# Hybrid attention layer with dilated and full branches, gating and norms

A Trainium2 kernel in raw Bass, and a series of changes to it. Each change is traced through the code, then its result is given.

The program normalises the input rows, transposes them on TensorE, and splits both activations and weights into a high and a low float32r part, so that each projection product is three accumulated matmuls. Weight chunks arrive through three raw slots. ScalarE (`highs`) and GpSimd (`lows`) turn each half chunk into a slot of a four-deep ring, and TensorE projects one step per half. Dilated and full attention heads are interleaved with these steps by slot number, with masks and minima on VectorE and exponentials on ScalarE, and their results are gated, merged and projected onto the residual. The engines run separate instruction streams, and cumulative semaphore counts such as `hi_ready`, `lo_ready`, `projected` and `proj_taken` order every buffer between them.

## The inputs

The reference program's inputs, by name, type and shape:

~~~text
x: float32 [1, 512, 1024]
norm_g: float32 [1, 1024]
w_in: float32 [1, 1024, 6656]
b_merge: float32 [1, 2048]
w_pa: float32 [1, 256, 1024]
w_pb: float32 [1, 512, 1024]
w_out: float32 [1, 1024, 1024]
final_g: float32 [1024]
~~~

## The kernel

This version passes the check below. Parts that the changes do not touch are left out, as marked.

~~~python
from contextlib import ExitStack
import concourse.bass as bass
from concourse import mybir
import numpy as np
F32 = mybir.dt.float32
F32R = mybir.dt.float32r
I32 = mybir.dt.int32
ALU = mybir.AluOpType
ACT = mybir.ActivationFunctionType
AX = mybir.AxisListType
P = 128
SEQ = 512
D = 1024
TT = SEQ // P
KT_D = D // P
HD = 64
HU = 4
UW = HU * HD
EPS = 1e-6
BIG = 1e32
BAND, QUAD, HEX, FULL = range(4)
UNITS = [BAND, QUAD, HEX, FULL, FULL]
NU = len(UNITS)
NH = NU * HU
NDIL = 3
DIL = [1, 4, 16]
C_A = NDIL * 3 * UW
C_ZA = C_A
C_B = C_ZA + UW
C_ZB = C_B + 3 * 2 * UW
C_RA = C_ZB + 2 * UW
C_RB = C_RA + D
def slopes(n):
    return [float(np.float32(2.0 ** (-8.0 * (i + 1) / n))) for i in range(n)]
SLOPE = slopes(NDIL * HU) + slopes(2 * HU)
CHUNKS = []
# ... lines 37 to 41 left out
NZ0 = 2 * 3 * NU
NR0 = NZ0 + 6
ND = D // P
for j in range(ND // 2):
    CHUNKS += [("ra", C_RA + 256 * j), ("rb", C_RB + 256 * j), ("y", 256 * j)]
NS = 2 * len(CHUNKS)
OUT_AT = len(CHUNKS) - 3
LOADS = [("w", c) for c in range(OUT_AT)] + [("out", 0), ("out", 1)] + \
        [("w", c) for c in range(OUT_AT, len(CHUNKS))] + [("out", 2), ("out", 3)]
NRAW = 3
WARM = 14
NRING = 4
LOAD_OF = {item: n for n, item in enumerate(LOADS)}
def step_kind(n):
    return CHUNKS[n // 2][0]
def pbank(n):
    return n % 2
def puse(n):
    return sum(1 for m in range(n) if m % 2 == n % 2 and step_kind(m) != "y")
def ysteps(n):
    return sum(1 for m in range(n) if step_kind(m) == "y")
def fills(kind):
    if kind == FULL:
        return [(0, P * (i + 1), [(i, 0, 0, P * (i + 1))]) for i in range(TT)]
    if kind == BAND:
        return [(P, 512, [(0, P, 0, P), (1, 256, 0, 256)]),
                (0, 512, [(2, 0, P, 256), (3, 256, 2 * P, 256)])]
    return [(0, 512, [(i, P * i, P * i, P) for i in range(TT)])]
def prow(kind):
    if kind == FULL:
        return [(P * i * (i + 1) // 2, P * (i + 1)) for i in range(TT)]
    if kind == BAND:
        return [(P, P), (256, 256), (512, 256), (768, 256)]
    return [(P * i, P) for i in range(TT)]
def pfill(kind, f):
    if kind == FULL:
        return P * f * (f + 1) // 2
    return 512 * f
def blocks(kind):
    out = []
    for i, (at, n) in enumerate(prow(kind)):
        for b in range(n // P):
            kt = b if kind == FULL else (i - n // P + 1 + b if kind == BAND else i)
            out.append((i, kt, at + P * b))
    return out
def minima(kind):
    if kind == FULL:
        return [(i, 1, i) for i in range(TT)]
    if kind == BAND:
        return [(0, 1, 0), (1, 1, 0), (2, 2, 1)]
    return [(0, TT, 0)]
class Head:
    pass
HEADS = []
# ... lines 96 to 103 left out
    _s, _m, _t = _s + len(x.fills), _m + len(x.minima), _t + x.tfills
    HEADS.append(x)
def scores_slot(h):
    return 6 * (h // HU + 1) + h % HU
SCORES = {scores_slot(h): h for h in range(NH)}
TURNS = {scores_slot(h) + 1: h for h in range(NH)}
VALUES = {scores_slot(h) + 2: h for h in range(NH)}
MISC = []
COEF = scores_slot(NDIL * HU - 1) + 3
MISC += [(COEF + 2 + 3 * c + g, "a", (c, g)) for c in range(2) for g in range(NDIL)]
MISC += [(NZ0 + 3 + c, "b", c) for c in range(4)]
MISC.sort(key=lambda m: m[0])
GATED_A = {NZ0 + 2: 0, NZ0 + 3: 1}
GATED_B = {NZ0 + 3 + c: c for c in range(4)}
GATED = [("a", 0), ("a", 1), ("b", 0), ("b", 1), ("b", 2), ("b", 3)]
assert COEF + 7 < NZ0 + 2
def gated_in(slot):
    return [n for n, (w, c) in enumerate(GATED)
            if (GATED_A if w == "a" else GATED_B).get(slot) == c]
def hybrid_layer_program(nc, x, norm_g, w_in, b_merge, w_pa, w_pb, w_out, final_g, out):
    stats_dram = nc.dram_tensor("stats_by_position", (SEQ, NDIL * 8), F32, kind="Internal").ap()
    top = ExitStack()
    with top:
        def sb(name, shape, dt, stack=top):
            return stack.enter_context(nc.sbuf_tensor(name, shape, dt))
        def sem(name):
            return top.enter_context(nc.semaphore(name))
# ... lines 131 to 136 left out
        d_full = sb("d_full", [P, 512], F32)
        d_band = sb("d_band", [P, 512], F32)
        d_quad = sb("d_quad", [P, P], F32)
        d_hex = sb("d_hex", [P, P], F32)
        ident = sb("ident", [P, P], F32)
        vecs = sb("vecs", [24, P], F32)
        gb = sb("gb", [P, 24], F32)
        hbias = sb("hbias", [P, 16], F32)
        ss = sb("ss", [P, 16], F32)
        unread = sb("unread", [P, 1], F32)
        var = sb("var", [P, 8], F32)
        rvar = sb("rvar", [P, 8], F32)
        rstd = sb("rstd", [P, 8], F32)
        hstack = ExitStack()
        hT_hi = sb("hT_hi", [P, KT_D, SEQ], F32R, hstack)
        hT_lo = sb("hT_lo", [P, KT_D, SEQ], F32R, hstack)
        xstack = ExitStack()
        xs = sb("xs", [P, TT, D], F32, xstack)
        squares = sb("squares", [P, TT, D], F32, xstack)
# ... lines 156 to 189 left out
        ps = top.enter_context(nc.psum_tensor("ps", [P, 8, 512], F32))
        def ybank(n):
            return SB if ysteps(n) % 2 == 0 else TB
        SB, TB, PVB, MB = 2, 4, 6, 7
        OUT_BANKS = [6, 7, 0, 1, 2, 3, 4, 5]
        x_in = [sem(f"x_in{i}") for i in range(TT)]
        vec_in = sem("vec_in")
        fg_in = sem("fg_in")
        raw_in = [sem(f"raw_in{i}") for i in range(NRAW)]
        const_step = sem("const_step")
        consts_ready = sem("consts_ready")
        squared = sem("squared")
        act_chain = sem("act_chain")
        dve_chain = sem("dve_chain")
        var_ready = sem("var_ready")
        rstd_ready = sem("rstd_ready")
        x_scaled = sem("x_scaled")
        vecs_turned = sem("vecs_turned")
        gb_ready = sem("gb_ready")
        x_turned = sem("x_turned")
        hT_hi_ready = sem("hT_hi_ready")
# ... lines 211 to 245 left out
        out_rstd = sem("out_rstd")
        out_done = sem("out_done")
        stored = [sem(f"stored{i}") for i in range(2)]
        w_in_t = w_in.rearrange("(k p) c -> p k c", p=P)
        w_pa_t = w_pa.rearrange("(k p) c -> p k c", p=P)
        w_pb_t = w_pb.rearrange("(k p) c -> p k c", p=P)
        w_out_t = w_out.rearrange("(k p) c -> p k c", p=P)
        x_t = x.rearrange("b (n p) d -> p (b n) d", p=P)
        out_t = out.rearrange("b (n p) d -> p (b n) d", p=P)
        def raw_waits(item):
            n = LOAD_OF[item]
            count = 0
            for m in range(n % NRAW, n + 1, NRAW):
                k, c = LOADS[m]
                count += 32 if k == "w" and CHUNKS[c][0] == "y" else 16
            return raw_in[n % NRAW], count
        def halves_before(n):
            return (2 * sum(1 for k, _ in LOADS[:n + 1] if k == "w"),
                    2 * sum(1 for k, _ in LOADS[:n + 1] if k == "out"))
        def raw_half(n):
            slot = LOAD_OF[("w", n // 2)] % NRAW
            kt = 6 if step_kind(n) == "y" else KT_D
            return raw[:, slot, 0:kt * 256].rearrange("p (k c) -> p k c", k=kt)[:, :, P * (n % 2):P * (n % 2) + P], kt
        def ring(t, n, kt):
            return t[:, n % NRING, 0:kt * P].rearrange("p (k c) -> p k c", k=kt)
        def raw_out(k):
            return raw[:, LOAD_OF[("out", k // 2)] % NRAW, D * (k % 2):D * (k % 2) + D]
        def wo(part, k):
            a, b = (wo_a_hi, wo_b_hi) if part == "hi" else (wo_a_lo, wo_b_lo)
            return a[:, k, :] if k < 5 else b[:, k - 5, :]
        def pair_ring(t, n):
            at = n // 2 * 2 % NRING
            return t[:, at:at + 2, :]
        def rows_of(kind, t, i):
            if kind in (QUAD, HEX):
                return t.rearrange("p (i r) -> p r i", r=TT)[:, i, :]
            return t[:, P * i:P * i + P]
        def residue_order(kind, t):
            return t if kind in (BAND, FULL) else t.rearrange("p (i r) -> p r i", r=TT)
        def residue_major(kind, t):
            return t if kind in (BAND, FULL) else t.rearrange("p (r i) -> p r i", r=TT)
        def nmin(h, i, n=1):
            if h.unit < NDIL:
                return stats[:, i:i + n, 8 * h.unit + h.local]
            return fmin[:, h.n - NDIL * HU, i:i + n]
        def psum_den(h, i):
            if h.unit < NDIL:
                return stats[:, i, 8 * h.unit + HU + h.local:8 * h.unit + HU + h.local + 1]
            return fsum[:, h.n - NDIL * HU, i:i + 1]
        def turn_taken_wait(eng, fill):
            eng.wait_ge(turn_taken[fill % 2], fill // 2 + 1)
        def proj_taken_wait(eng, n):
            eng.wait_ge(proj_taken[pbank(n)], puse(n) + 1)
        block = top.enter_context(nc.Block())
        @block.sync
        def _(sp):
            for i in range(TT):
                sp.dma_start(xs[:, i, :], x_t[:, i, :]).then_inc(x_in[i], 16)
            for n, (k, c) in enumerate(LOADS):
                if n >= NRAW:
                    ring_n, out_n = halves_before(n - NRAW)
                    sp.wait_ge(hi_ready, ring_n)
                    sp.wait_ge(lo_ready, ring_n)
                    if out_n:
                        sp.wait_ge(wo_hi_ready, out_n)
                        sp.wait_ge(wo_lo_ready, out_n)
                slot, s = raw[:, n % NRAW, :], raw_in[n % NRAW]
                if k == "out":
                    sp.dma_start(slot.rearrange("p (k c) -> p k c", k=2), w_out_t[:, 2 * c:2 * c + 2, :]).then_inc(s, 16)
                elif CHUNKS[c][0] == "y":
                    at = CHUNKS[c][1]
                    dst = slot[:, 0:6 * 256].rearrange("p (k c) -> p k c", k=6)
                    sp.dma_start(dst[:, 0:2, :], w_pa_t[:, :, at:at + 256]).then_inc(s, 16)
                    sp.dma_start(dst[:, 2:6, :], w_pb_t[:, :, at:at + 256]).then_inc(s, 16)
                else:
                    at = CHUNKS[c][1]
                    sp.dma_start(slot.rearrange("p (k c) -> p k c", k=KT_D), w_in_t[:, :, at:at + 256]).then_inc(s, 16)
                if n == 3:
                    sp.dma_start(fg[:, :], final_g.partition_broadcast(P)).then_inc(fg_in, 16)
            sp.wait_ge(projected, NS - 2)
            for i in range(2):
                sp.dma_start(res[:, i, :], x_t[:, i, :]).then_inc(res_in[i], 16)
            for i in range(TT):
                sp.wait_ge(out_done, i + 1)
                sp.dma_start(out_t[:, i, :], res[:, i % 2, :]).then_inc(stored[i % 2], 16)
                if i + 2 < TT:
                    sp.wait_ge(stored[i % 2], 16)
                    sp.dma_start(res[:, i % 2, :], x_t[:, i + 2, :]).then_inc(res_in[i % 2], 16)
            for i in range(2):
                sp.wait_ge(stored[i], 32)
        @block.gpsimd
        def _(pool):
            steps = [0]
            def link(ins):
                ins.then_inc(const_step, 1)
                steps[0] += 1
                pool.wait_ge(const_step, steps[0])
            link(nc.gpsimd.memset(ident[:], 0.0))
            nc.gpsimd.affine_select(out=ident[:], in_=ident[:], compare_op=ALU.not_equal, fill=1.0, base=0,
                                    pattern=[[-1, P]], channel_multiplier=1).then_inc(consts_ready, 1)
            pool.wait_ge(consts_ready, 1)
            def lows(n):
                pool.wait_ge(hi_ready, n + 1)
                s, count = raw_waits(("w", n // 2))
                pool.wait_ge(s, count)
                if n >= NRING:
                    pool.wait_ge(projected, n - 2)
                src, kt = raw_half(n)
                nc.gpsimd.tensor_tensor(ring(w_lo, n, kt), src, ring(w_hi, n, kt).bitcast(F32),
                                        ALU.subtract).then_inc(lo_ready, 1)
            link(nc.gpsimd.iota(d_full[:], [[-1, 512]], base=384, channel_multiplier=1,
                                allow_small_or_imprecise_dtypes=True))
            link(nc.gpsimd.affine_select(out=d_full[:], in_=d_full[:], compare_op=ALU.is_ge, fill=BIG, base=384,
                                         pattern=[[-1, 512]], channel_multiplier=1))
            band = d_band[:].rearrange("p (a c) -> p a c", a=2)
            link(nc.gpsimd.iota(band, [[0, 2], [-1, 256]], base=P, channel_multiplier=1,
                                allow_small_or_imprecise_dtypes=True))
            link(nc.gpsimd.affine_select(out=band, in_=band, compare_op=ALU.is_ge, fill=BIG, base=P,
                                         pattern=[[0, 2], [-1, 256]], channel_multiplier=1))
            link(nc.gpsimd.affine_select(out=band, in_=band, compare_op=ALU.is_ge, fill=BIG, base=0,
                                         pattern=[[0, 2], [1, 256]], channel_multiplier=-1))
            link(nc.gpsimd.iota(d_quad[:], [[-4, P]], base=0, channel_multiplier=4,
                                allow_small_or_imprecise_dtypes=True))
            link(nc.gpsimd.affine_select(out=d_quad[:], in_=d_quad[:], compare_op=ALU.is_ge, fill=BIG, base=0,
                                         pattern=[[-1, P]], channel_multiplier=1))
            nc.gpsimd.iota(d_hex[:].bitcast(I32), [[-1, P]], base=0, channel_multiplier=1).then_inc(consts_ready, 1)
            pool.wait_ge(consts_ready, 2)
            for n in range(NS):
                lows(n)
        @block.tensor
        def _(pe):
            pe.wait_ge(consts_ready, 1)
            for _ in range(WARM):
                pe.matmul(ps[:, 0, 0:P], ident[:, :], ident[:, :], start=True, stop=True)
            pe.wait_ge(vec_in, 32)
            pe.transpose(ps[:, 7, 0:24], vecs[:, :], ident[0:24, 0:24]).then_inc(vecs_turned, 1)
            for i in range(TT):
                pe.wait_ge(x_scaled, i + 1)
                if i == 0:
                    pe.wait_ge(gb_ready, 1)
                for k in range(KT_D):
                    last = pe.transpose(ps[:, k, P * i:P * i + P], xs[:, i, P * k:P * k + P], ident[:, :])
                last.then_inc(x_turned, 1)
            def weights_wait(n):
                pe.wait_ge(hi_ready, n + 1)
                pe.wait_ge(lo_ready, n + 1)
            def term(out, k, kts, wh, wl, hh, hl):
                pe.matmul(out, wh, hh, start=(k == 0), stop=False)
                pe.matmul(out, wh, hl, start=False, stop=False)
                return pe.matmul(out, wl, hh, start=False, stop=(k == kts - 1))
            def step_pieces(n):
                kind = step_kind(n)
                def start():
                    weights_wait(n)
# ... lines 400 to 412 left out
                def column_tile(k):
                    if n < 2:
                        pe.wait_ge(hT_lo_ready, max(k, n) + 1)
                    last = term(ps[:, pbank(n), :], k, KT_D, ring(w_hi, n, KT_D)[:, k, :],
                                ring(w_lo, n, KT_D)[:, k, :], hT_hi[:, k, :], hT_lo[:, k, :])
                    if k == KT_D - 1:
                        last.then_inc(projected, 1)
                def value_rows(i, ks):
                    kind_u = UNITS[n // 6]
                    t = 2 * (n % 2) + i
                    for k in ks:
                        hh, hl = (rows_of(kind_u, h[:, k, :], t) for h in (hT_hi, hT_lo))
                        wh, wl = (pair_ring(w, n)[:, :, P * k:P * k + P] for w in (w_hi, w_lo))
                        o = ps[:, pbank(n), UW * i:UW * i + UW].rearrange("p (j c) -> p j c", j=2)
                        pe.matmul(o, hh, wh, start=(k == 0), stop=False)
                        pe.matmul(o, hl, wh, start=False, stop=False)
                        last = pe.matmul(o, hh, wl, start=False, stop=(k == KT_D - 1))
                    if i == 1 and ks[-1] == KT_D - 1:
                        last.then_inc(projected, 1)
                def branches(ks):
                    for k in ks:
                        b = k >= 2
                        last = term(ps[:, ybank(n) + b, :], k - 2 * b, 4 if b else 2, ring(w_hi, n, 6)[:, k, :],
                                    ring(w_lo, n, 6)[:, k, :], gat_hi[:, k, :], gat_lo[:, k, :])
                    if ks[-1] == 5:
                        last.then_inc(projected, 1)
# ... lines 439 to 460 left out
            def scores(h, f):
# ... lines 462 to 465 left out
                K, Q = (t[h.part:h.part + HD, u % 2, h.pair, :] for t in (KTs, QTs))
# ... lines 467 to 473 left out
            def turns(h, f):
                for f in [f]:
                    if h.t0 + f >= 2:
                        turn_taken_wait(pe, h.t0 + f - 2)
                    for b, (i, _, at) in enumerate(h.blocks[4 * f:4 * f + 4]):
                        pe.wait_ge(exp_ready, TT * h.n + i + 1)
                        last = pe.transpose(ps[:, TB + (h.t0 + f) % 2, P * b:P * b + P],
                                            probs[:, h.n % 2, at:at + P], ident[:, :])
                    last.then_inc(turned, 1)
# ... lines 483 to 515 left out
            for i in range(TT):
                banks = [OUT_BANKS[2 * i], OUT_BANKS[2 * i + 1]]
                if 2 in banks or 4 in banks:
                    pe.wait_ge(y_taken, ysteps(NS) - (4 in banks) * (ybank(NS - 1) != 4))
                if 0 in banks:
                    proj_taken_wait(pe, NS - 3)
                    proj_taken_wait(pe, NS - 4)
                if MB in banks:
                    pe.wait_ge(misc_taken, len(MISC))
                    pe.wait_ge(values_taken, NH)
                order = [(k, e) for k in range(KT_D) for e in range(2)] if i == 0 else \
                        [(k, e) for e in range(2) for k in range(KT_D)]
                for k, e in order:
# ... lines 529 to 534 left out
                    mh, ml = mrg_hi[:, k, P * i:P * i + P], mrg_lo[:, k, P * i:P * i + P]
                    pe.matmul(o, mh, wo("hi", k)[:, cols], start=(k == 0), stop=False)
                    pe.matmul(o, mh, wo("lo", k)[:, cols], start=False, stop=False)
                    last = pe.matmul(o, ml, wo("hi", k)[:, cols], start=False, stop=(k == KT_D - 1))
                    if k == KT_D - 1:
                        last.then_inc(out_ready, 1)
        @block.scalar
        def _(act):
            def highs(n):
                s, count = raw_waits(("w", n // 2))
                act.wait_ge(s, count)
                if n >= NRING:
                    act.wait_ge(projected, n - 2)
                src, kt = raw_half(n)
                nc.scalar.copy(ring(w_hi, n, kt), src).then_inc(hi_ready, 1)
            def wo_highs(k):
                s, count = raw_waits(("out", k // 2))
                act.wait_ge(s, count)
                if k == 0:
                    act.wait_ge(gated_lo, 6)
                    act.wait_ge(gated_hi, 6)
                if k == 5:
                    act.wait_ge(projected, NS - 2)
                nc.scalar.copy(wo("hi", k), raw_out(k)).then_inc(wo_hi_ready, 1)
            act.dma_start(vecs[0:8, :], norm_g.rearrange("l (k p) -> (l k) p", p=P)).then_inc(vec_in, 16)
            act.dma_start(vecs[8:24, :], b_merge.rearrange("l (k p) -> (l k) p", p=P)).then_inc(vec_in, 16)
            act.wait_ge(consts_ready, 1)
            nc.scalar.activation(unread[:], ident[:, 0:1], ACT.Sqrt)
            for i in range(TT):
                act.wait_ge(x_in[i], 16)
                nc.scalar.activation(squares[:, i, :], xs[:, i, :], ACT.Square,
                                     accum_out=ss[:, i:i + 1]).then_inc(squared, 1)
                if i:
                    act.wait_ge(var_ready, i)
                    nc.scalar.activation(rstd[:, i - 1:i], rvar[:, i - 1:i], ACT.Sqrt).then_inc(rstd_ready, 1)
            act.wait_ge(var_ready, TT)
            nc.scalar.activation(rstd[:, TT - 1:TT], rvar[:, TT - 1:TT], ACT.Sqrt).then_inc(rstd_ready, 1)
            highs(0)
            highs(1)
            act.wait_ge(x_turned, TT)
            act.wait_ge(gb_ready, 1)
            for k in range(KT_D):
                nc.scalar.activation(hT_hi[:, k, :], ps[:, k, :], ACT.Copy,
                                     scale=gb[:, k:k + 1]).then_inc(hT_hi_ready, 1)
            def take_step(n):
                kind = step_kind(n)
                u, j = n // 6, n % 2
                src = ps[:, pbank(n), :]
                if kind in ("q", "v"):
                    act.wait_ge(projected, n + 1)
                    if kind == "q":
                        if u >= 2:
                            act.wait_ge(scored, HEADS[HU * (u - 1)].s0)
                        dst = QTs[:, u % 2, j, :]
                        nc.scalar.activation(residue_major(UNITS[u], dst), residue_order(UNITS[u], src), ACT.Copy,
                                             scale=HD ** -0.5).then_inc(proj_taken[pbank(n)], 1)
                    else:
                        if u >= 2:
                            act.wait_ge(valued, HU * (u - 1))
                        nc.scalar.copy(Vs[:, u % 2, 2 * j:2 * j + 2, :].rearrange("p t c -> p (t c)"),
                                       src).then_inc(proj_taken[pbank(n)], 1)
                elif kind == "z":
                    act.wait_ge(projected, n + 1)
                    nc.scalar.activation(zf[:, n - NZ0, :], src, ACT.Tanh, scale=0.5).then_inc(z_tanh, 1)
                elif kind in ("ra", "rb"):
                    act.wait_ge(projected, n + 1)
                    b = kind == "rb"
                    c = 2 * ((n - NR0) // 6) + j
                    if n < NR0 + 6:
                        act.wait_ge(turned, _t)
                    else:
                        act.wait_ge(merged, 2 * ((n - NR0) // 6))
                    nc.scalar.activation(gate[:, 2 * b + j, :], src, ACT.Tanh, scale=0.5,
                                         bias=hbias[:, 8 * b + c:8 * b + c + 1]).then_inc(proj_taken[pbank(n)], 1)
            def take_turns(h):
                for f in range(h.tfills):
                    if (h.t0 + f) % 2 == 0:
                        act.wait_ge(turned, h.t0 + f + 1)
                        if h.n >= 2:
                            act.wait_ge(valued, h.n - 1)
                        n = P * len(h.blocks[4 * f:4 * f + 4])
                        nc.scalar.copy(probsT[:, h.n % 2, 512 * f:512 * f + n],
                                       ps[:, TB, 0:n]).then_inc(turn_taken[0], 1)
            def exps(h):
                for i, (at, n) in enumerate(h.rows):
                    k = [a <= i < a + c for a, c, _ in h.minima].index(True)
                    act.wait_ge(min_ready, h.m0 + k + 1)
                    row = probs[:, h.n % 2, at:at + n]
                    nc.scalar.activation(row, row, ACT.Exp, bias=nmin(h, i), scale=-1.0,
                                         accum_out=psum_den(h, i)).then_inc(exp_ready, 1)
            def by_position(g):
                if DIL[g] == 1:
                    return [(stats_dram.rearrange("(n p) c -> p n c", p=P), slice(0, P))]
                return [(stats_dram.rearrange("(p n) c -> p n c", p=P), slice(0, P))]
            n_out = [0]
            def store_stats(g):
                act.wait_ge(exp_ready, TT * HU * (g + 1))
                for view, part in by_position(g):
                    act.dma_start(view[:, :, 8 * g:8 * g + 8], stats[part, :, 8 * g:8 * g + 8]).then_inc(stats_out, 16)
                    n_out[0] += 1
            def load_stats():
                act.wait_ge(stats_out, 16 * n_out[0])
                for g in range(NDIL):
                    for view, part in by_position(g):
                        dst = stats3[part, TT * g:TT * g + TT, :, :].rearrange("p n g c -> p n (g c)")
                        act.dma_start(dst, view).then_inc(stats_in, 16)
            def merged_high(n):
                d = ysteps(n)
                act.wait_ge(merged, d + 1)
                nc.scalar.copy(mrg_hi[:, d, :], ysum[:, d % 2, :]).then_inc(mrg_hi_ready, 1)
            for s in range(NS):
                if s:
                    take_step(s - 1)
                if s + 2 < NS:
                    highs(s + 2)
                if s and step_kind(s - 1) == "y":
                    merged_high(s - 1)
                if s == 2 * OUT_AT - 3:
                    for k in range(4):
                        wo_highs(k)
                if s >= NS - 2:
                    for k in (4, 5) if s == NS - 2 else (6, 7):
                        wo_highs(k)
                if s - 1 >= 0:
                    for n in gated_in(s - 1):
# ... lines 660 to 662 left out
                        else:
                            act.wait_ge(misc_taken, [m[1:] for m in MISC].index(("b", c)) + 1)
                        t = c if w == "a" else 2 + c
                        nc.scalar.copy(gat_hi[:, t, :], zf[:, t, :]).then_inc(gated_hi, 1)
# ... lines 667 to 679 left out
            for i in range(TT):
# ... lines 681 to 684 left out
                act.wait_ge(out_var, i + 1)
                nc.scalar.activation(rstd[:, 4 + i:5 + i], rvar[:, 4 + i:5 + i], ACT.Sqrt).then_inc(out_rstd, 1)
        @block.vector
        def _(dve):
            chain = [0]
            def link(ins):
                ins.then_inc(dve_chain, 1)
                chain[0] += 1
                dve.wait_ge(dve_chain, chain[0])
            dve.wait_ge(vecs_turned, 1)
            link(nc.vector.tensor_copy(gb[:], ps[:, 7, 0:24]))
            nc.vector.tensor_scalar(hbias[:], gb[:, 8:24], 0.5, None, ALU.mult).then_inc(gb_ready, 1)
            def scale_rows(i):
                dve.wait_ge(rstd_ready, i + 1)
                nc.vector.tensor_scalar(xs[:, i, :], xs[:, i, :], rstd[:, i:i + 1], None,
                                        ALU.mult).then_inc(x_scaled, 1)
            for i in range(TT):
                dve.wait_ge(squared, i + 1)
                link(nc.vector.tensor_scalar(var[:, i:i + 1], ss[:, i:i + 1], 1.0 / D, EPS, ALU.mult, ALU.add))
                nc.vector.reciprocal(rvar[:, i:i + 1], var[:, i:i + 1]).then_inc(var_ready, 1)
                if i:
                    scale_rows(i - 1)
            scale_rows(TT - 1)
            for k in range(KT_D):
                dve.wait_ge(hT_hi_ready, k + 1)
                nc.vector.scalar_tensor_tensor(out=hT_lo[:, k, :], in0=ps[:, k, :], scalar=gb[:, k:k + 1],
                                               in1=hT_hi[:, k, :].bitcast(F32), op0=ALU.mult,
                                               op1=ALU.subtract).then_inc(hT_lo_ready, 1)
            def wo_lows(k):
                dve.wait_ge(wo_hi_ready, k + 1)
                nc.vector.tensor_tensor(wo("lo", k), raw_out(k), wo("hi", k).bitcast(F32),
                                        ALU.subtract).then_inc(wo_lo_ready, 1)
            def take_step(n):
                kind, u, j = step_kind(n), n // 6, n % 2
                if kind == "k":
                    dve.wait_ge(projected, n + 1)
                    if u >= 2:
                        dve.wait_ge(scored, HEADS[HU * (u - 1)].s0)
                    nc.vector.tensor_copy(residue_major(UNITS[u], KTs[:, u % 2, j, :]),
                                          residue_order(UNITS[u], ps[:, pbank(n), :])).then_inc(proj_taken[pbank(n)], 1)
                elif kind == "z":
                    z = zf[:, n - NZ0, :]
                    dve.wait_ge(z_tanh, n - NZ0 + 1)
                    nc.vector.scalar_tensor_tensor(out=z, in0=z, scalar=1.0, in1=ps[:, pbank(n), :],
                                                   op0=ALU.add, op1=ALU.mult).then_inc(proj_taken[pbank(n)], 1)
            def take_misc(m, what, at):
                dve.wait_ge(misc_ready, m + 1)
                src = ps[:, MB, :]
                if what == "a":
                    c, g = at
                    acc = dil_T[:, c, :]
                    if g == 0:
                        nc.vector.tensor_copy(acc, src).then_inc(misc_taken, 1)
                    else:
                        dve.wait_ge(misc_taken, m)
                        acc = residue_order(g, acc)
                        nc.vector.tensor_tensor(acc, residue_major(g, src), acc, ALU.add).then_inc(misc_taken, 1)
                else:
                    z = zf[:, 2 + at, :]
                    proj_taken_wait(dve, NZ0 + 2 + at)
                    nc.vector.tensor_tensor(z, src, z, ALU.mult).then_inc(misc_taken, 1)
            def gate_dilated(c):
                n = GATED.index(("a", c))
                m = [w == "a" and at == (c, NDIL - 1) for _, w, at in MISC].index(True)
                dve.wait_ge(misc_taken, m + 1)
                proj_taken_wait(dve, NZ0 + c)
                nc.vector.tensor_tensor(zf[:, c, :], dil_T[:, c, :], zf[:, c, :], ALU.mult).then_inc(dil_gated, 1)
            def gated_lows(n):
                w, c = GATED[n]
                t = c if w == "a" else 2 + c
                dve.wait_ge(gated_hi, n + 1)
                nc.vector.tensor_tensor(gat_lo[:, t, :], zf[:, t, :], gat_hi[:, t, :].bitcast(F32),
                                        ALU.subtract).then_inc(gated_lo, 1)
            def take_turns(h):
                for f in range(h.tfills):
                    if (h.t0 + f) % 2 == 1:
                        dve.wait_ge(turned, h.t0 + f + 1)
                        if h.n >= 2:
                            dve.wait_ge(valued, h.n - 1)
                        n = P * len(h.blocks[4 * f:4 * f + 4])
                        nc.vector.tensor_copy(probsT[:, h.n % 2, 512 * f:512 * f + n],
                                              ps[:, TB + 1, 0:n]).then_inc(turn_taken[1], 1)
            def mask_fill(h, f):
                lo, hi, _ = h.fills[f]
# ... lines 769 to 782 left out
                nc.vector.scalar_tensor_tensor(out=dst, in0=dist, scalar=SLOPE[h.n], in1=src, op0=ALU.mult,
                                               op1=ALU.subtract).then_inc(masked, 1)
            def min_rows(h, k):
                i, n, f = h.minima[k]
                dve.wait_ge(masked, h.s0 + f + 1)
                at, w = h.rows[i]
                src = probs[:, h.n % 2, at:at + n * w].rearrange("p (i c) -> p i c", i=n)
                nc.vector.tensor_reduce(nmin(h, i, n), src, AX.X, ALU.min).then_inc(min_ready, 1)
            def softmax_in(h):
                k = 0
                for f in range(len(h.fills)):
                    mask_fill(h, f)
                    while k < len(h.minima) and h.minima[k][2] < f:
                        min_rows(h, k)
                        k += 1
                while k < len(h.minima):
                    min_rows(h, k)
                    k += 1
            def take_values(h):
                dve.wait_ge(valued, h.n + 1)
                src = ps[:, PVB, 0:UW].rearrange("p (t c) -> p t c", t=TT)
                if h.unit < NDIL:
                    dst = o_dil[:, h.unit, :, HD * h.local:HD * h.local + HD]
                    nc.vector.tensor_copy(dst, src).then_inc(values_taken, 1)
                else:
                    n = h.n - NDIL * HU
                    dve.wait_ge(exp_ready, TT * (h.n + 1))
                    link(nc.vector.reciprocal(frec[:, n, :], fsum[:, n, :]))
                    nc.vector.tensor_tensor(o_full[:, :, HD * n:HD * n + HD], src,
                                            frec[:, n, :].unsqueeze(2).broadcast_to([P, TT, HD]),
                                            ALU.mult).then_inc(values_taken, 1)
            def coef_begin():
                dve.wait_ge(stats_in, 16 * NDIL)
                m = [stats3[:, :, g, 0:HU] for g in range(NDIL)]
                link(nc.vector.tensor_tensor(gmin[:], m[0], m[1], ALU.min))
                link(nc.vector.tensor_tensor(gmin[:], gmin[:], m[2], ALU.min))
                nc.vector.tensor_tensor(gdif[:], gmin[:].unsqueeze(2).broadcast_to([P, NDIL * TT, NDIL, HU]),
                                        stats3[:, :, :, 0:HU], ALU.subtract).then_inc(gdif_ready, 1)
            def coef_end():
                dve.wait_ge(gexp_ready, 1)
                link(nc.vector.tensor_tensor(gsum[:], gexp[:], stats3[:, :, :, HU:2 * HU], ALU.mult))
                link(nc.vector.tensor_tensor(gtot[:], gsum[:, :, 0, :], gsum[:, :, 1, :], ALU.add))
                link(nc.vector.tensor_tensor(gtot[:], gtot[:], gsum[:, :, 2, :], ALU.add))
                link(nc.vector.reciprocal(grec[:], gtot[:]))
                for g in range(NDIL):
                    r = slice(TT * g, TT * g + TT)
                    last = nc.vector.tensor_tensor(coef[:, r, :], gexp[:, r, g, :], grec[:, r, :], ALU.mult)
                    link(last)
            def scale_group(g):
                dve.wait_ge(values_taken, HU * (g + 1))
                o = o_dil[:, g, :, :].rearrange("p t (h c) -> p (t h) c", c=HD)
                c = coef[:, TT * g:TT * g + TT, :].rearrange("p t h -> p (t h)")
                nc.vector.tensor_tensor(o, o, c.unsqueeze(2).broadcast_to([P, TT * HU, HD]),
                                        ALU.mult).then_inc(o_scaled, 1)
            def merge(n):
                d, j = ysteps(n), n % 2
                dve.wait_ge(projected, n + 1)
                proj_taken_wait(dve, n - 2)
                proj_taken_wait(dve, n - 4)
                if d >= 1:
                    dve.wait_ge(mrg_hi_ready, d)
                link(nc.vector.scalar_tensor_tensor(out=ysum[:, 0, :] if d % 2 == 0 else ysum[:, 1, :],
                                                    in0=gate[:, j, :], scalar=1.0, in1=ps[:, ybank(n), :],
                                                    op0=ALU.add, op1=ALU.mult))
                g = gate[:, 2 + j, :]
                nc.vector.scalar_tensor_tensor(out=g, in0=g, scalar=1.0, in1=ps[:, ybank(n) + 1, :], op0=ALU.add,
                                               op1=ALU.mult).then_inc(y_taken, 1)
                dve.wait_ge(y_taken, d + 1)
                acc = ysum[:, d % 2, :]
                nc.vector.tensor_tensor(acc, acc, g, ALU.add).then_inc(merged, 1)
                dve.wait_ge(mrg_hi_ready, d + 1)
                nc.vector.tensor_tensor(mrg_lo[:, d, :], acc, mrg_hi[:, d, :].bitcast(F32),
                                        ALU.subtract).then_inc(mrg_lo_ready, 1)
            dve.wait_ge(consts_ready, 2)
            apart = d_hex[:].bitcast(I32)
            link(nc.vector.tensor_scalar(apart, apart, 3, None, ALU.bitwise_and))
            link(nc.vector.tensor_scalar(d_hex[:], apart, 1.0, BIG, ALU.min, ALU.mult))
            link(nc.vector.tensor_tensor(d_hex[:], d_hex[:], d_quad[:], ALU.max))
            for s in range(NS):
                if s:
                    take_step(s - 1)
                if s and step_kind(s - 1) == "y":
                    merge(s - 1)
                if s == 2 * OUT_AT - 3:
                    for k in range(4):
                        wo_lows(k)
                if s >= NS - 2:
                    for k in (4, 5) if s == NS - 2 else (6, 7):
                        wo_lows(k)
                if s == COEF + 1:
                    coef_end()
                if COEF < s <= COEF + NDIL:
                    scale_group(s - COEF - 1)
                if s == COEF:
                    coef_begin()
                for m, (slot, what, at) in enumerate(MISC):
                    if slot == s:
                        take_misc(m, what, at)
                if s in VALUES:
# ... lines 882 to 892 left out
            for i in range(TT):
                dve.wait_ge(res_in[i % 2], 16 * (i // 2 + 1))
                r = res[:, i % 2, :]
                for e in range(2):
                    half = r[:, 512 * e:512 * e + 512]
                    dve.wait_ge(out_ready, 2 * i + e + 1)
                    nc.vector.scalar_tensor_tensor(out=half, in0=ps[:, OUT_BANKS[2 * i + e], :], scalar=0.25,
                                                   in1=half, op0=ALU.mult, op1=ALU.add).then_inc(res_added, 1)
                dve.wait_ge(res_squared, 2 * i + 2)
                a = 4 + 2 * i
                link(nc.vector.tensor_tensor(var[:, 4 + i:5 + i], ss[:, a:a + 1], ss[:, a + 1:a + 2], ALU.add))
                link(nc.vector.tensor_scalar(var[:, 4 + i:5 + i], var[:, 4 + i:5 + i], 1.0 / D, EPS,
                                             ALU.mult, ALU.add))
                nc.vector.reciprocal(rvar[:, 4 + i:5 + i], var[:, 4 + i:5 + i]).then_inc(out_var, 1)
                dve.wait_ge(out_rstd, i + 1)
                nc.vector.scalar_tensor_tensor(out=r, in0=r, scalar=rstd[:, 4 + i:5 + i], in1=fg[:], op0=ALU.mult,
                                               op1=ALU.mult).then_inc(out_done, 1)
_INS = ["x", "norm_g", "w_in", "b_merge", "w_pa", "w_pb", "w_out", "final_g"]
_FLAT = {"w_in", "w_pa", "w_pb", "w_out"}
def kernel(**inputs):
# ... lines 913 to 916 left out
    for name in _INS:
# ... lines 918 to 921 left out
        args.append(nc.dram_tensor(f"in_{name}", a.shape, mybir.dt.from_np(a.dtype), kind="ExternalInput").ap())
    out = nc.dram_tensor("out_0", (1, SEQ, D), F32, kind="ExternalOutput").ap()
# ... lines 924 to 927 left out
~~~

## The check

Each version is built for the chip and then run in the instruction-level simulator with its race detector on. The run must end, and the outputs must be finite and agree with the reference within bounds. A version can fail by a data race (a PSUM bank conflict among them), a semaphore race, a deadlock, NaN or inf, wrong values, a read of memory that it has not written, or a refusal by the build. The simulator fills memory that was never written with NaN and refuses most reads of bytes that still belong to an earlier tile.

## Change 1, to the kernel above

~~~diff
--- before.py
+++ after.py
@@ -49,7 +49,6 @@
 LOADS = [("w", c) for c in range(OUT_AT)] + [("out", 0), ("out", 1)] + \
         [("w", c) for c in range(OUT_AT, len(CHUNKS))] + [("out", 2), ("out", 3)]
 NRAW = 3
-WARM = 14
 NRING = 4
 LOAD_OF = {item: n for n, item in enumerate(LOADS)}
 def step_kind(n):
@@ -143,7 +142,6 @@
         gb = sb("gb", [P, 24], F32)
         hbias = sb("hbias", [P, 16], F32)
         ss = sb("ss", [P, 16], F32)
-        unread = sb("unread", [P, 1], F32)
         var = sb("var", [P, 8], F32)
         rvar = sb("rvar", [P, 8], F32)
         rstd = sb("rstd", [P, 8], F32)
@@ -375,8 +373,6 @@
         @block.tensor
         def _(pe):
             pe.wait_ge(consts_ready, 1)
-            for _ in range(WARM):
-                pe.matmul(ps[:, 0, 0:P], ident[:, :], ident[:, :], start=True, stop=True)
             pe.wait_ge(vec_in, 32)
             pe.transpose(ps[:, 7, 0:24], vecs[:, :], ident[0:24, 0:24]).then_inc(vecs_turned, 1)
             for i in range(TT):
@@ -558,8 +554,6 @@
                 nc.scalar.copy(wo("hi", k), raw_out(k)).then_inc(wo_hi_ready, 1)
             act.dma_start(vecs[0:8, :], norm_g.rearrange("l (k p) -> (l k) p", p=P)).then_inc(vec_in, 16)
             act.dma_start(vecs[8:24, :], b_merge.rearrange("l (k p) -> (l k) p", p=P)).then_inc(vec_in, 16)
-            act.wait_ge(consts_ready, 1)
-            nc.scalar.activation(unread[:], ident[:, 0:1], ACT.Sqrt)
             for i in range(TT):
                 act.wait_ge(x_in[i], 16)
                 nc.scalar.activation(squares[:, i, :], xs[:, i, :], ACT.Square,
@@ -570,12 +564,13 @@
             act.wait_ge(var_ready, TT)
             nc.scalar.activation(rstd[:, TT - 1:TT], rvar[:, TT - 1:TT], ACT.Sqrt).then_inc(rstd_ready, 1)
             highs(0)
-            highs(1)
             act.wait_ge(x_turned, TT)
             act.wait_ge(gb_ready, 1)
             for k in range(KT_D):
                 nc.scalar.activation(hT_hi[:, k, :], ps[:, k, :], ACT.Copy,
                                      scale=gb[:, k:k + 1]).then_inc(hT_hi_ready, 1)
+                if k in (3, 7):
+                    highs(1 + k // 7)
             def take_step(n):
                 kind = step_kind(n)
                 u, j = n // 6, n % 2
@@ -645,7 +640,7 @@
             for s in range(NS):
                 if s:
                     take_step(s - 1)
-                if s + 2 < NS:
+                if 2 < s + 2 < NS:
                     highs(s + 2)
                 if s and step_kind(s - 1) == "y":
                     merged_high(s - 1)
~~~

The change drops the `WARM` matmuls and the `unread` Sqrt with its `consts_ready` wait, issues `highs(1)` and `highs(2)` inside the `hT_hi` loop, and starts the main loop's `highs` at step 3. Two things are to be checked: whether nothing else on ScalarE relied on the removed `consts_ready` wait, and whether `highs` runs exactly once per step in ascending order, as `hi_ready` counts assume.

The removed `act.wait_ge(consts_ready, 1)` guarded the activation that read `ident`. The ScalarE instructions after it, up to `act.wait_ge(x_turned, TT)`, read `xs`, `rvar` and `raw` behind waits on `x_in`, `var_ready` and `raw_in`. The transposes that raise `x_turned` stand behind TensorE's own `pe.wait_ge(consts_ready, 1)`, so all later ScalarE work is still ordered behind `ident`. The dropped activation and matmuls carry no `then_inc`, and the transposes rewrite all of bank 0.

`highs(0)` runs first. `highs(1 + k // 7)` gives `highs(1)` at `k` = 3 and `highs(2)` at `k` = 7. The guard `2 < s + 2 < NS` rejects `s` = 0, so the main loop issues `highs(3)` up to `highs(NS - 1)`. Each step gets one call, in ascending order, and `hi_ready` at `n + 1` still names half `n`.

Both early calls have `n` below `NRING` and need only loads 0 and 1, which SP issues without waiting. `x_turned` and `gb_ready` need no `hi_ready`, so no circle forms.

Verdict: it passes the check.

Result: the version passed the check.

## Change 2, to the kernel above

~~~diff
--- before.py
+++ after.py
@@ -196,6 +196,7 @@
         vec_in = sem("vec_in")
         fg_in = sem("fg_in")
         raw_in = [sem(f"raw_in{i}") for i in range(NRAW)]
+        first_half_in = [sem(f"first_half_in{i}") for i in range(2)]
         const_step = sem("const_step")
         consts_ready = sem("consts_ready")
         squared = sem("squared")
@@ -252,12 +253,14 @@
         w_out_t = w_out.rearrange("(k p) c -> p k c", p=P)
         x_t = x.rearrange("b (n p) d -> p (b n) d", p=P)
         out_t = out.rearrange("b (n p) d -> p (b n) d", p=P)
-        def raw_waits(item):
+        def raw_waits(item, half=0):
+            if item == ("w", 0):
+                return first_half_in[half], 16
             n = LOAD_OF[item]
             count = 0
             for m in range(n % NRAW, n + 1, NRAW):
                 k, c = LOADS[m]
-                count += 32 if k == "w" and CHUNKS[c][0] == "y" else 16
+                count += 0 if m == 0 else 32 if k == "w" and CHUNKS[c][0] == "y" else 16
             return raw_in[n % NRAW], count
         def halves_before(n):
             return (2 * sum(1 for k, _ in LOADS[:n + 1] if k == "w"),
@@ -319,7 +322,12 @@
                     sp.dma_start(dst[:, 2:6, :], w_pb_t[:, :, at:at + 256]).then_inc(s, 16)
                 else:
                     at = CHUNKS[c][1]
-                    sp.dma_start(slot.rearrange("p (k c) -> p k c", k=KT_D), w_in_t[:, :, at:at + 256]).then_inc(s, 16)
+                    dst = slot.rearrange("p (k c) -> p k c", k=KT_D)
+                    if n == 0:
+                        sp.dma_start(dst[:, :, 0:P], w_in_t[:, :, at:at + P]).then_inc(first_half_in[0], 16)
+                        sp.dma_start(dst[:, :, P:256], w_in_t[:, :, at + P:at + 256]).then_inc(first_half_in[1], 16)
+                    else:
+                        sp.dma_start(dst, w_in_t[:, :, at:at + 256]).then_inc(s, 16)
                 if n == 3:
                     sp.dma_start(fg[:, :], final_g.partition_broadcast(P)).then_inc(fg_in, 16)
             sp.wait_ge(projected, NS - 2)
@@ -346,7 +354,7 @@
             pool.wait_ge(consts_ready, 1)
             def lows(n):
                 pool.wait_ge(hi_ready, n + 1)
-                s, count = raw_waits(("w", n // 2))
+                s, count = raw_waits(("w", n // 2), n % 2)
                 pool.wait_ge(s, count)
                 if n >= NRING:
                     pool.wait_ge(projected, n - 2)
@@ -370,22 +378,28 @@
                                          pattern=[[-1, P]], channel_multiplier=1))
             nc.gpsimd.iota(d_hex[:].bitcast(I32), [[-1, P]], base=0, channel_multiplier=1).then_inc(consts_ready, 1)
             pool.wait_ge(consts_ready, 2)
-            for n in range(NS):
+            pool.wait_ge(hi_ready, 1)
+            pool.wait_ge(first_half_in[1], 16)
+            src, kt = raw_half(1)
+            nc.gpsimd.tensor_copy(ring(w_hi, 1, kt), src).then_inc(hi_ready, 1)
+            pool.wait_ge(lo_ready, 1)
+            for n in range(1, NS):
                 lows(n)
         @block.tensor
         def _(pe):
             pe.wait_ge(consts_ready, 1)
             for _ in range(WARM):
                 pe.matmul(ps[:, 0, 0:P], ident[:, :], ident[:, :], start=True, stop=True)
-            pe.wait_ge(vec_in, 32)
-            pe.transpose(ps[:, 7, 0:24], vecs[:, :], ident[0:24, 0:24]).then_inc(vecs_turned, 1)
             for i in range(TT):
                 pe.wait_ge(x_scaled, i + 1)
-                if i == 0:
-                    pe.wait_ge(gb_ready, 1)
                 for k in range(KT_D):
                     last = pe.transpose(ps[:, k, P * i:P * i + P], xs[:, i, P * k:P * k + P], ident[:, :])
                 last.then_inc(x_turned, 1)
+                if i == 1:
+                    pe.wait_ge(vec_in, 32)
+                    pe.transpose(ps[:, 7, SEQ - 24:SEQ], vecs[:, :], ident[0:24, 0:24]).then_inc(vecs_turned, 1)
+                if i == 2:
+                    pe.wait_ge(gb_ready, 1)
             def weights_wait(n):
                 pe.wait_ge(hi_ready, n + 1)
                 pe.wait_ge(lo_ready, n + 1)
@@ -541,7 +555,7 @@
         @block.scalar
         def _(act):
             def highs(n):
-                s, count = raw_waits(("w", n // 2))
+                s, count = raw_waits(("w", n // 2), n % 2)
                 act.wait_ge(s, count)
                 if n >= NRING:
                     act.wait_ge(projected, n - 2)
@@ -564,13 +578,9 @@
                 act.wait_ge(x_in[i], 16)
                 nc.scalar.activation(squares[:, i, :], xs[:, i, :], ACT.Square,
                                      accum_out=ss[:, i:i + 1]).then_inc(squared, 1)
-                if i:
-                    act.wait_ge(var_ready, i)
-                    nc.scalar.activation(rstd[:, i - 1:i], rvar[:, i - 1:i], ACT.Sqrt).then_inc(rstd_ready, 1)
-            act.wait_ge(var_ready, TT)
-            nc.scalar.activation(rstd[:, TT - 1:TT], rvar[:, TT - 1:TT], ACT.Sqrt).then_inc(rstd_ready, 1)
+                act.wait_ge(var_ready, i + 1)
+                nc.scalar.activation(rstd[:, i:i + 1], rvar[:, i:i + 1], ACT.Sqrt).then_inc(rstd_ready, 1)
             highs(0)
-            highs(1)
             act.wait_ge(x_turned, TT)
             act.wait_ge(gb_ready, 1)
             for k in range(KT_D):
@@ -691,9 +701,6 @@
                 ins.then_inc(dve_chain, 1)
                 chain[0] += 1
                 dve.wait_ge(dve_chain, chain[0])
-            dve.wait_ge(vecs_turned, 1)
-            link(nc.vector.tensor_copy(gb[:], ps[:, 7, 0:24]))
-            nc.vector.tensor_scalar(hbias[:], gb[:, 8:24], 0.5, None, ALU.mult).then_inc(gb_ready, 1)
             def scale_rows(i):
                 dve.wait_ge(rstd_ready, i + 1)
                 nc.vector.tensor_scalar(xs[:, i, :], xs[:, i, :], rstd[:, i:i + 1], None,
@@ -702,9 +709,15 @@
                 dve.wait_ge(squared, i + 1)
                 link(nc.vector.tensor_scalar(var[:, i:i + 1], ss[:, i:i + 1], 1.0 / D, EPS, ALU.mult, ALU.add))
                 nc.vector.reciprocal(rvar[:, i:i + 1], var[:, i:i + 1]).then_inc(var_ready, 1)
-                if i:
-                    scale_rows(i - 1)
-            scale_rows(TT - 1)
+                if i == 2:
+                    dve.wait_ge(vecs_turned, 1)
+                    link(nc.vector.tensor_copy(gb[:], ps[:, 7, SEQ - 24:SEQ]))
+                    nc.vector.tensor_scalar(hbias[:], gb[:, 8:24], 0.5, None, ALU.mult).then_inc(gb_ready, 1)
+                scale_rows(i)
+            dve.wait_ge(hi_ready, 1)
+            src, kt = raw_half(0)
+            nc.vector.tensor_tensor(ring(w_lo, 0, kt), src, ring(w_hi, 0, kt).bitcast(F32),
+                                    ALU.subtract).then_inc(lo_ready, 1)
             for k in range(KT_D):
                 dve.wait_ge(hT_hi_ready, k + 1)
                 nc.vector.scalar_tensor_tensor(out=hT_lo[:, k, :], in0=ps[:, k, :], scalar=gb[:, k:k + 1],
~~~

The change splits the first weight load, moves its second high copy to GpSimd and its first low to VectorE, and moves the `vecs` transpose between the x transposes. Two things are to be checked: whether `gb` is copied from `ps[:, 7, SEQ - 24:SEQ]` before x transposes overwrite it, and whether `hi_ready` reaching 2 always means that GpSimd's copy into `w_hi` has finished.

TensorE writes the turned `vecs` into columns 488 to 511 of bank 7 after the transposes of `i` = 1. Among the x transposes, only `i` = 3 reaches those columns. VectorE closes its copy into `gb` with `link`, its next instruction raises `gb_ready`, and TensorE waits for that after `i` = 2. The first place holds.

`hi_ready` now has two writers. `highs(0)` makes it 1; GpSimd waits for that, copies half 1 and adds one. ScalarE's next call is `highs(2)`, at `s` = 0. It waits for `raw_in[1]`, and 2 is below `NRING`, so no `projected` wait applies. The `x_turned` and `gb_ready` waits before it do not depend on GpSimd's copy either.

For load 3, SP executes `sp.wait_ge(hi_ready, ring_n)` with `ring_n` = 2. Halves 0 and 1 can meet it, and so can halves 0 and 2. On a chip the following `lo_ready` wait would still hold this load until `lows(1)`; the check refuses the ambiguous count itself: a semaphore race.

Verdict: it fails with a semaphore race.

Result: the version failed with a semaphore race.

~~~text
SemaphoreRace: Activation (I-3404) increments semaphore 124:hi_ready from 2 to 3 and is not ordered after SP (I-61)'s wait for it >= 2, which can be met by Pool (I-217) (incremented it to 2) and also by this update: on hardware the wait may pass after either.
~~~

## Change 3, to the kernel above

~~~diff
--- before.py
+++ after.py
@@ -49,7 +49,6 @@
 LOADS = [("w", c) for c in range(OUT_AT)] + [("out", 0), ("out", 1)] + \
         [("w", c) for c in range(OUT_AT, len(CHUNKS))] + [("out", 2), ("out", 3)]
 NRAW = 3
-WARM = 14
 NRING = 4
 LOAD_OF = {item: n for n, item in enumerate(LOADS)}
 def step_kind(n):
@@ -110,13 +109,14 @@
 VALUES = {scores_slot(h) + 2: h for h in range(NH)}
 MISC = []
 COEF = scores_slot(NDIL * HU - 1) + 3
-MISC += [(COEF + 2 + 3 * c + g, "a", (c, g)) for c in range(2) for g in range(NDIL)]
+MISC += [(COEF + 2, "a", (0, 0)), (COEF + 3, "a", (0, 1)), (COEF + 4, "a", (0, 2)),
+         (COEF + 7, "a", (1, 0)), (COEF + 8, "a", (1, 1)), (COEF + 9, "a", (1, 2))]
 MISC += [(NZ0 + 3 + c, "b", c) for c in range(4)]
 MISC.sort(key=lambda m: m[0])
-GATED_A = {NZ0 + 2: 0, NZ0 + 3: 1}
+GATED_A = {NZ0 + 3: 0, NZ0 + 4: 1}
 GATED_B = {NZ0 + 3 + c: c for c in range(4)}
-GATED = [("a", 0), ("a", 1), ("b", 0), ("b", 1), ("b", 2), ("b", 3)]
-assert COEF + 7 < NZ0 + 2
+GATED = [("a", 0), ("b", 0), ("a", 1), ("b", 1), ("b", 2), ("b", 3)]
+assert COEF + 9 <= NZ0 + 3
 def gated_in(slot):
     return [n for n, (w, c) in enumerate(GATED)
             if (GATED_A if w == "a" else GATED_B).get(slot) == c]
@@ -375,8 +375,6 @@
         @block.tensor
         def _(pe):
             pe.wait_ge(consts_ready, 1)
-            for _ in range(WARM):
-                pe.matmul(ps[:, 0, 0:P], ident[:, :], ident[:, :], start=True, stop=True)
             pe.wait_ge(vec_in, 32)
             pe.transpose(ps[:, 7, 0:24], vecs[:, :], ident[0:24, 0:24]).then_inc(vecs_turned, 1)
             for i in range(TT):
@@ -576,6 +574,8 @@
             for k in range(KT_D):
                 nc.scalar.activation(hT_hi[:, k, :], ps[:, k, :], ACT.Copy,
                                      scale=gb[:, k:k + 1]).then_inc(hT_hi_ready, 1)
+                if k in (3, 7):
+                    highs(1 + k // 7)
             def take_step(n):
                 kind = step_kind(n)
                 u, j = n // 6, n % 2
~~~

The change removes the `WARM` matmuls, reschedules `MISC` and reorders `GATED`, and adds `highs(1)` and `highs(2)` calls inside the `hT_hi` loop. Two things are to be checked: whether `highs` runs exactly once for each step, so that each `hi_ready` count names one half, and whether the counts of `gated_hi` and `gated_lo` still name the right tile under the new `GATED` order.

ScalarE still calls `highs(1)` right after `highs(0)`, and the new line `highs(1 + k // 7)` calls it again at `k` = 3. The first call brings `hi_ready` to 2, which releases `lows(1)` on GpSimd. That instruction reads `ring(w_hi, n, kt)` for half 1. The second call writes the same ring slot. It waits for `raw_in[0]` at 16, already met, and 1 is below `NRING`, so no `projected` wait applies. ScalarE does not wait for `lo_ready` there, so the write is unordered against GpSimd's read of `w_hi`: a data race.

The same call also moves `hi_ready` to 3 before half 2 exists, and `highs(2)` is doubled too, at `k` = 7 and at `s` = 0. Those wrong counts mislead consumers only once the repeated `highs(1)` has completed, so the overwrite is met first.

In `GATED`, slots `NZ0 + 3` to `NZ0 + 6` yield indices 0 and 1, 2 and 3, 4, 5. `gated_lows(n)` waits for `n + 1` and reads `GATED[n]`, so those counts agree.

Verdict: it fails with a data race.

Result: the version failed with a data race.

~~~text
RaceCondition: Single-core race (core 0)
WRITE(w_hi) without proper synchronization with prior op READ(w_hi) which is Pool instruction #17, but this WRITE is only synchronized with Pool instructions through #7.
Prior Instruction I-219 :  PL TensorTensor wait:S[raw_in0]>=16 out=[dt.float32r@w_lo_set+1024:[[4096, 128], [1, 1024]]] in=[dt.float32@raw_set+128:[[6144, 128], [256, 8], [1, 128]], dt.float32@w_hi_set+1024:[[4096, 128], [1, 1024]]] op=AluOpType.subtract  update:S[lo_ready]++1
Current Instruction I-3386 : ACT TensorCopy wait:S[raw_in0]>=16 out=[dt.float32r@w_hi_set+1024:[[4096, 128], [1, 1024]]] in=[dt.float32@raw_set+128:[[6144, 128], [256, 8], [1, 128]]]  update:S[hi_ready]++1
~~~

## Change 4, on top of change 1

~~~diff
--- before.py
+++ after.py
@@ -49,6 +49,7 @@
 LOADS = [("w", c) for c in range(OUT_AT)] + [("out", 0), ("out", 1)] + \
         [("w", c) for c in range(OUT_AT, len(CHUNKS))] + [("out", 2), ("out", 3)]
 NRAW = 3
+WARM = 14
 NRING = 4
 LOAD_OF = {item: n for n, item in enumerate(LOADS)}
 def step_kind(n):
@@ -109,13 +110,14 @@
 VALUES = {scores_slot(h) + 2: h for h in range(NH)}
 MISC = []
 COEF = scores_slot(NDIL * HU - 1) + 3
-MISC += [(COEF + 2 + 3 * c + g, "a", (c, g)) for c in range(2) for g in range(NDIL)]
+MISC += [(COEF + 2, "a", (0, 0)), (COEF + 3, "a", (0, 1)), (COEF + 4, "a", (0, 2)),
+         (COEF + 7, "a", (1, 0)), (COEF + 8, "a", (1, 1)), (COEF + 9, "a", (1, 2))]
 MISC += [(NZ0 + 3 + c, "b", c) for c in range(4)]
 MISC.sort(key=lambda m: m[0])
-GATED_A = {NZ0 + 2: 0, NZ0 + 3: 1}
+GATED_A = {NZ0 + 3: 0, NZ0 + 4: 1}
 GATED_B = {NZ0 + 3 + c: c for c in range(4)}
-GATED = [("a", 0), ("a", 1), ("b", 0), ("b", 1), ("b", 2), ("b", 3)]
-assert COEF + 7 < NZ0 + 2
+GATED = [("a", 0), ("b", 0), ("a", 1), ("b", 1), ("b", 2), ("b", 3)]
+assert COEF + 9 <= NZ0 + 3
 def gated_in(slot):
     return [n for n, (w, c) in enumerate(GATED)
             if (GATED_A if w == "a" else GATED_B).get(slot) == c]
@@ -142,6 +144,7 @@
         gb = sb("gb", [P, 24], F32)
         hbias = sb("hbias", [P, 16], F32)
         ss = sb("ss", [P, 16], F32)
+        unread = sb("unread", [P, 1], F32)
         var = sb("var", [P, 8], F32)
         rvar = sb("rvar", [P, 8], F32)
         rstd = sb("rstd", [P, 8], F32)
@@ -640,7 +643,7 @@
             for s in range(NS):
                 if s:
                     take_step(s - 1)
-                if 2 < s + 2 < NS:
+                if s + 2 < NS:
                     highs(s + 2)
                 if s and step_kind(s - 1) == "y":
                     merged_high(s - 1)
@@ -854,16 +857,16 @@
             link(nc.vector.tensor_scalar(d_hex[:], apart, 1.0, BIG, ALU.min, ALU.mult))
             link(nc.vector.tensor_tensor(d_hex[:], d_hex[:], d_quad[:], ALU.max))
             for s in range(NS):
-                if s:
-                    take_step(s - 1)
-                if s and step_kind(s - 1) == "y":
-                    merge(s - 1)
                 if s == 2 * OUT_AT - 3:
                     for k in range(4):
                         wo_lows(k)
                 if s >= NS - 2:
                     for k in (4, 5) if s == NS - 2 else (6, 7):
                         wo_lows(k)
+                if s:
+                    take_step(s - 1)
+                if s and step_kind(s - 1) == "y":
+                    merge(s - 1)
                 if s == COEF + 1:
                     coef_end()
                 if COEF < s <= COEF + NDIL:
~~~

The change restores `WARM` and `unread` as unused names, reschedules `MISC` and `GATED`, widens the main loop's `highs` guard, and puts `wo_lows` before `take_step` and `merge` on VectorE. Two things are to be checked: whether `highs` still runs exactly once per step, and whether each `wo_hi_ready` count that `wo_lows` awaits can be reached without a `merge` placed behind it.

In the version it starts from, `highs(1 + k // 7)` issues `highs(2)` at `k` = 7, and the guard `2 < s + 2 < NS` skips it at `s` = 0. With `if s + 2 < NS:` the main loop calls `highs(2)` a second time. Both copies write ring slot 2 of `w_hi`. The second waits only for `raw_in[1]` at 16, already met, and 2 is below `NRING`, so no semaphore orders it behind the first. The bytes are equal, but `hi_ready` then reaches 4 without half 3, so on a chip `lows(3)` can read a slot not yet written.

At `s == NS - 1` VectorE waits in `wo_lows(6)` for `wo_hi_ready` 7. ScalarE reaches `wo_highs(6)` only after `merged_high(NS - 2)`, which waits for `merged` 7. `merge(NS - 2)` raises that, and it now stands behind `wo_lows(6)` on VectorE. This circle is a deadlock.

The double write comes in the first trip and the circle in the last, so the data race on `w_hi` is met first.

Verdict: it fails with a data race.

Result: the version failed with a data race.

~~~text
RaceCondition: Single-core race (core 0)
WRITE(w_hi) without proper synchronization with prior op WRITE(w_hi) which is Activation instruction #21, but this WRITE is only synchronized with Activation instructions through #10.
Prior Instruction I-3388 : ACT TensorCopy wait:S[raw_in1]>=16 out=[dt.float32r@w_hi_set+2048:[[4096, 128], [1, 1024]]] in=[dt.float32@raw_set+2048:[[6144, 128], [256, 8], [1, 128]]]  update:S[hi_ready]++1
Current Instruction I-3390 : ACT TensorCopy wait:S[raw_in1]>=16 out=[dt.float32r@w_hi_set+2048:[[4096, 128], [1, 1024]]] in=[dt.float32@raw_set+2048:[[6144, 128], [256, 8], [1, 128]]]  update:S[hi_ready]++1
~~~

## Change 5, on top of change 1

This one passes the check and is taken as given; a later change starts from it.

~~~diff
--- before.py
+++ after.py
@@ -109,13 +109,14 @@
 VALUES = {scores_slot(h) + 2: h for h in range(NH)}
 MISC = []
 COEF = scores_slot(NDIL * HU - 1) + 3
-MISC += [(COEF + 2 + 3 * c + g, "a", (c, g)) for c in range(2) for g in range(NDIL)]
+MISC += [(COEF + 2, "a", (0, 0)), (COEF + 3, "a", (0, 1)), (COEF + 4, "a", (0, 2)),
+         (COEF + 7, "a", (1, 0)), (COEF + 8, "a", (1, 1)), (COEF + 9, "a", (1, 2))]
 MISC += [(NZ0 + 3 + c, "b", c) for c in range(4)]
 MISC.sort(key=lambda m: m[0])
-GATED_A = {NZ0 + 2: 0, NZ0 + 3: 1}
+GATED_A = {NZ0 + 3: 0, NZ0 + 4: 1}
 GATED_B = {NZ0 + 3 + c: c for c in range(4)}
-GATED = [("a", 0), ("a", 1), ("b", 0), ("b", 1), ("b", 2), ("b", 3)]
-assert COEF + 7 < NZ0 + 2
+GATED = [("a", 0), ("b", 0), ("a", 1), ("b", 1), ("b", 2), ("b", 3)]
+assert COEF + 9 <= NZ0 + 3
 def gated_in(slot):
     return [n for n, (w, c) in enumerate(GATED)
             if (GATED_A if w == "a" else GATED_B).get(slot) == c]
~~~

## Change 6, to the kernel above

~~~diff
--- before.py
+++ after.py
@@ -375,8 +375,6 @@
         @block.tensor
         def _(pe):
             pe.wait_ge(consts_ready, 1)
-            for _ in range(WARM):
-                pe.matmul(ps[:, 0, 0:P], ident[:, :], ident[:, :], start=True, stop=True)
             pe.wait_ge(vec_in, 32)
             pe.transpose(ps[:, 7, 0:24], vecs[:, :], ident[0:24, 0:24]).then_inc(vecs_turned, 1)
             for i in range(TT):
~~~

The change removes the loop of `WARM` matmuls that wrote `ps[:, 0, 0:P]` at the start of the TensorE program. Two things are to be checked: whether every later read of bank 0 of `ps` finds data that another TensorE instruction wrote, and whether each later accumulation group clears the written-bits itself, through `start=True` on its first matmul, without relying on the removed ones.

The 14 removed matmuls wrote columns 0 to 127 of bank 0 and carried no `then_inc`, so no semaphore count changes. After them, `pe.transpose(ps[:, k, P * i:P * i + P], ...)` runs for `k` 0 to 7 and `i` 0 to 3, which fills all 512 columns of all eight banks. ScalarE reads `ps[:, 0, :]` into `hT_hi` behind `x_turned` at `TT`, and VectorE reads it behind `hT_hi_ready`. Both find what the transposes wrote. `pe.wait_ge(consts_ready, 1)` stays, so `ident` is still ordered before its first use.

Bank 0 now meets the x transposes as banks 1 to 6 always did, with no matmul of this program before them. Later groups there begin with `start=(k == 0)`: in `term`, in `value_rows`, and in the output loop, whose `OUT_BANKS` include 0. The Trainium skill's page on PSUM states that such a first matmul clears the written-bits of its whole bank on the quadrants it writes. No group depends on bits left by the removed matmuls; only the clock warm-up is lost.

Verdict: it passes the check.

Result: the version passed the check.

## Change 7, to the kernel above

~~~diff
--- before.py
+++ after.py
@@ -558,8 +558,6 @@
                 nc.scalar.copy(wo("hi", k), raw_out(k)).then_inc(wo_hi_ready, 1)
             act.dma_start(vecs[0:8, :], norm_g.rearrange("l (k p) -> (l k) p", p=P)).then_inc(vec_in, 16)
             act.dma_start(vecs[8:24, :], b_merge.rearrange("l (k p) -> (l k) p", p=P)).then_inc(vec_in, 16)
-            act.wait_ge(consts_ready, 1)
-            nc.scalar.activation(unread[:], ident[:, 0:1], ACT.Sqrt)
             for i in range(TT):
                 act.wait_ge(x_in[i], 16)
                 nc.scalar.activation(squares[:, i, :], xs[:, i, :], ACT.Square,
~~~

The change removes ScalarE's early wait on `consts_ready` and the Sqrt activation that wrote `unread` from `ident`. Two things are to be checked: whether no later ScalarE instruction depends on that wait for data that GpSimd writes, and whether no instruction reads `unread` or counts on a semaphore increment from the removed activation.

The removed wait stood directly before an activation that read `ident[:, 0:1]`. What ScalarE runs next reads `xs` behind `x_in[i]`, `rvar` behind `var_ready`, and `raw` behind `raw_in`, none of which GpSimd writes. Then comes `act.wait_ge(x_turned, TT)`. The transposes that raise it follow TensorE's `pe.wait_ge(consts_ready, 1)`, so every ScalarE instruction after that line is still ordered behind GpSimd's `ident`. The removed wait asked only for count 1, so it never covered the distance masks.

The activation's output was `unread[:]`, and it had no `then_inc`, so no semaphore loses an increment and no wait changes its meaning. The printed lines name `unread` twice: in its allocation and as this output. The other thing the activation did was to bring in the Sqrt table early. The Trainium skill's page on ScalarE says that the compiler back end places a table load before every activation that needs one, so the Sqrt that writes `rstd` still gets its table. The removal can change when tables are loaded, but not the values.

Verdict: it passes the check.

Result: the version passed the check.

## Change 8, on top of change 5

~~~diff
--- before.py
+++ after.py
@@ -621,7 +621,10 @@
             def by_position(g):
                 if DIL[g] == 1:
                     return [(stats_dram.rearrange("(n p) c -> p n c", p=P), slice(0, P))]
-                return [(stats_dram.rearrange("(p n) c -> p n c", p=P), slice(0, P))]
+                if DIL[g] == 4:
+                    return [(stats_dram.rearrange("(p n) c -> p n c", p=P), slice(0, P))]
+                v = stats_dram.rearrange("(i n r) c -> r i n c", n=4, r=4)
+                return [(v[r], slice(32 * r, 32 * r + 32)) for r in range(4)]
             n_out = [0]
             def store_stats(g):
                 act.wait_ge(exp_ready, TT * HU * (g + 1))
~~~

The change gives the dilation-16 group its own `by_position` views, four 32-partition pieces in place of one DMA, for both storing and loading statistics. Two things are to be checked: whether partition `32 * r + i` of tile `n` holds position `16 * i + 4 * n + r` in that group's `stats`, and whether the `stats_in` wait of `16 * NDIL` in `coef_begin` covers every load into `stats3`.

`rows_of` and `residue_order` treat `QUAD` and `HEX` alike, with `"p (i r) -> p r i"` and `r=TT`. Partition `p` of tile `n` therefore holds position `4 * p + n` in the dilation-16 group too. The new view puts partition `32 * r + i` of tile `n` at row `16 * i + 4 * n + r`. Partition 1 of tile 0 holds position 4 but is stored at row 16. The mapping is wrong, and groups 0 and 1 would read those rows back at the wrong positions.

`load_stats` issues one DMA per view, each adding 16 to `stats_in`. The views now number 1, 1 and 4, so six loads add 96. `coef_begin` still has `dve.wait_ge(stats_in, 16 * NDIL)`, which is 48. All six are in flight on one semaphore, so increments of any of them can meet 48 while pieces of `stats3` have not landed. VectorE then reads them in `gmin`.

This wait is reached at slot `COEF`, whereas the misplaced statistics show only when the outputs are compared, so the semaphore race is met first.

Verdict: it fails with a semaphore race.

Result: the version failed with a semaphore race.

~~~text
SemaphoreRace: DVE (I-4180) waits for semaphore $142 stats_in >= 48, which can be met by Activation (I-3622) (incremented it to 16), Activation (I-3623) (incremented it to 32), Activation (I-3624) (incremented it to 48) and also by Activation (I-3625) (incremented it to 64), Activation (I-3626) (incremented it to 80), Activation (I-3627) (incremented it to 96): on hardware the wait may pass after either.
~~~
